# A change to a kernel

A Trainium2 kernel in raw Bass. Each change is traced through the code before it is run; then its result is given, and at the end why.

## The inputs

From the reference program:

~~~python
D_MODEL = 1024
BATCH = 1
SEQ = 1024
DEPTH = 1
CONV_WIDTH = 4
RMS_EPS = 1e-6
LRU_WIDTH = D_MODEL
LRU_HEADS = 16
LRU_HEAD_DIM = LRU_WIDTH // LRU_HEADS
LRU_C = 8.0
SSD_INNER = 2 * D_MODEL
SSD_HEAD_DIM = 64
SSD_HEADS = SSD_INNER // SSD_HEAD_DIM
SSD_GROUPS = 4
SSD_HEADS_PER_GROUP = SSD_HEADS // SSD_GROUPS
SSD_STATE = 128
SSD_CHUNK = 128
SSD_CONV_DIM = SSD_INNER + 2 * SSD_GROUPS * SSD_STATE
PEER_HEADS = 8
PEER_KEYS = 128
PEER_EXPERTS = PEER_KEYS * PEER_KEYS
PEER_TOPK = 16
PEER_QUERY_DIM = 256
PEER_HALF = PEER_QUERY_DIM // 2
PEER_TOKEN_BLOCK = 128
IN_DIM = LRU_WIDTH + SSD_INNER + SSD_CONV_DIM + SSD_HEADS + 2 * D_MODEL
kernel_name = 'hybrid_rglru_ssd_peer_block'
~~~

The reference program's inputs, by name, type and shape:

~~~text
x: float32 [1, 1024, 1024]
c: float32 [1, 1024]
w_ada: float32 [1, 1024, 6144]
b_ada: float32 [1, 6144]
norm_pre_mix: float32 [1, 1024]
norm_post_mix: float32 [1, 1024]
norm_pre_ffn: float32 [1, 1024]
norm_post_ffn: float32 [1, 1024]
w_in: float32 [1, 1024, 8224]
lru_conv_w: float32 [1, 4, 1024]
lru_conv_b: float32 [1, 1024]
lru_wa: float32 [1, 16, 64, 64]
lru_ba: float32 [1, 1024]
lru_wx: float32 [1, 16, 64, 64]
lru_bx: float32 [1, 1024]
lru_lambda: float32 [1, 1024]
ssd_conv_w: float32 [1, 4, 3072]
ssd_conv_b: float32 [1, 3072]
ssd_dt_bias: float32 [1, 32]
ssd_a_log: float32 [1, 32]
ssd_d: float32 [1, 32]
ssd_norm_w: float32 [1, 2048]
w_lru_out: float32 [1, 1024, 1024]
w_ssd_out: float32 [1, 2048, 1024]
w_o: float32 [1, 1024, 1024]
peer_wq: float32 [1, 1024, 2048]
peer_sub_keys: float32 [1, 8, 2, 128, 128]
peer_down: float32 [1, 16384, 1024]
peer_up: float32 [1, 16384, 1024]
~~~

## The kernel

This version passes the check below. Parts that the changes do not touch are left out, as marked.

~~~python
from contextlib import ExitStack
import concourse.bass as bass
from concourse import mybir
F32 = mybir.dt.float32
F32R = mybir.dt.float32r
BF16 = mybir.dt.bfloat16
U32 = mybir.dt.uint32
ALU = mybir.AluOpType
ACT = mybir.ActivationFunctionType
AX = mybir.AxisListType
P = 128
T = 1024
TB = T // P
TH = 512
D = 1024
KD = D // P
CW = 4
EPS = 1e-6
LRU_C = 8.0
SI = 2048
SH = 32
SG = 4
SHG = SH // SG
SP_ = SI // SH
XBC = SI + 2 * SG * P
COL_LRU, COL_Z, COL_XBC = 0, D, D + SI
# ... lines 27 to 43 left out
class Machine:
# ... lines 45 to 47 left out
    def sb(self, stack, name, shape, dt=F32):
        return stack.enter_context(self.nc.sbuf_tensor(name, shape, dt))
    def ps(self, stack, name, shape, dt=F32):
        return stack.enter_context(self.nc.psum_tensor(name, shape, dt))
    def kept_sem(self, name):
        return self.stack.enter_context(self.nc.semaphore(name))
    def sem(self, name):
        self.phase_sems.append(self.nc.alloc_semaphore(name))
        return self.phase_sems[-1]
# ... lines 57 to 61 left out
def vectors_and_norm(m, inp, keep):
    nc = m.nc
    with ExitStack() as st:
        rows = m.sb(st, "vec_rows", [P, 3, P])
        x_in = m.sb(st, "x_in", [P, TB, D])
        junk = m.sb(st, "square_out", [P, D])
        w_ada = m.sb(st, "w_ada_sb", [P, 4, KD, TH])
        diag = m.sb(st, "mod_diag", [P, 4, P])
        ssq = m.sb(st, "x_ssq", [P, TB])
        std = m.sb(st, "x_std", [P, TB])
        rstd = m.sb(st, "x_rstd", [P, TB])
        h_full = m.sb(st, "h_full", [P, 2, TH])
# ... lines 74 to 81 stand in the diff
        cols, mod, gate_rows = keep["cols"], keep["mod"], keep["gate_rows"]
        hT = keep["hT"]
        consts_ready = keep["consts_ready"]
# ... lines 85 to 119 left out
        with nc.Block() as block:
            @block.sync
            def _(sp):
# ... lines 123 to 136 left out
                for n in range(FIRST):
                    piece(n)
                    for t in (2 * n, 2 * n + 1):
                        sp.dma_start(x_in[:, t, :], inp["x"][0, t * P:(t + 1) * P, :]).then_inc(x_loaded[t // 2], 16)
                for g, (seg, norm) in enumerate(((2, "norm_post_mix"), (5, "norm_post_ffn"))):
                    sp.dma_start(gate_rows[:, g, :], inp["b_ada"][0, seg * D:(seg + 1) * D].partition_broadcast(P)
                                 ).then_inc(row_vecs_loaded, 16)
                    sp.dma_start(norm_rows[:, g, :], inp[norm][0].partition_broadcast(P)).then_inc(row_vecs_loaded, 16)
# ... lines 145 to 147 left out
            def _(pool):
                pool.memset(ident[:], 0.0).then_inc(consts_set, 1)
                pool.memset(tri[:], 1.0).then_inc(consts_set, 1)
                pool.memset(ones[:], 1.0).then_inc(consts_ready, 1)
                pool.memset(eps[:], EPS).then_inc(consts_ready, 1)
# ... lines 153 to 158 left out
            def _(act):
# ... lines 160 to 162 left out
                for t in range(TB):
                    act.wait_ge(x_loaded[t // 2], 32)
                    act.activation(junk[:], x_in[:, t, :], ACT.Square, accum_out=ssq[:, t:t + 1]).then_inc(ssq_ready, 1)
                    act.wait_ge(ssq_ready, t + 1)
                act.activation(std[:], ssq[:], ACT.Sqrt, bias=eps[:], scale=1.0 / D).then_inc(std_ready, 1)
                for n in range(TURNS):
                    k, half = divmod(n, 2)
                    act.wait_ge(full_ready, n + 1)
                    act.copy(hT[0][:, k, half * TH:(half + 1) * TH], h_full[:, n % 2, :]).then_inc(hi_ready, 1)
            @block.vector
            def _(dve):
# ... lines 174 to 177 left out
                dve.tensor_copy(c_wide[:], c_cols[:].unsqueeze(2).to_broadcast([P, KD, P])).then_inc(c_ready, 1)
# ... lines 179 to 181 left out
                for t in range(TB):
                    dve.tensor_scalar(x_in[:, t, :], x_in[:, t, :], rstd[:, t:t + 1], None, ALU.mult).then_inc(xn_ready, 1)
                def piece(n):
                    i, half = divmod(n, 2)
                    dve.wait_ge(piece_done, n + 1)
                    if i < 4:
                        blocks = slice(half * 4, half * 4 + 4)
                        dve.wait_ge(mod_step, 2 * n)
                        dve.tensor_tensor(diag[:], ps_r[n % 4][:].rearrange("p (a b) -> p a b", b=P),
                                          ident[:].unsqueeze(1).to_broadcast([P, 4, P]), ALU.mult).then_inc(piece_out, 1)
# ... lines 192 to 231 left out
                dve.tensor_tensor(gate_rows[:], gate_rows[:], norm_rows[:], ALU.mult).then_inc(rows_ready, 1)
            @block.tensor
            def _(pe):
                pe.wait_ge(consts_ready, 4)
                pe.wait_ge(vec_loaded, 16 * VECS)
                for t, (row, n) in enumerate(VEC_TILES):
                    if t >= 2:
                        pe.wait_ge(cols_ready, t - 1)
                    pe.transpose(ps_a[t % 2][:, 0:n], rows[0:n, t, :], ident[0:n, 0:n]).then_inc(cols_turned, 1)
# ... lines 241 to 265 left out
def pairs(eng, lo, hi, body):
    assert lo % 2 == 0 and hi % 2 == 0
    if lo == 0:
        body(0, 0)
        body(1, 1)
        lo = 2
    with eng.Fori(lo // 2, hi // 2) as p:
        body(p * 2, 0)
        body(p * 2 + 1, 1)
# ... lines 275 to 280 left out
    for sem in sems:
# ... lines 282 to 284 left out
def project_in(m, inp, keep, scratch):
    nc = m.nc
    N_LRU, N_XBC, N_Z, N_GATE = KD, XBC // P, SI // P, 2 * KD
    B_XBC = N_LRU
    B_Z = B_XBC + N_XBC
# ... lines 290 to 292 left out
    ident, hT, cols, sp_in, sp_out = keep["ident"], keep["hT"], keep["cols"], keep["sp_in"], keep["sp_out"]
    tri_, ones_ = keep["tri"][:], keep["ones"][:]
    with ExitStack() as st:
        w_raw = m.sb(st, "w_raw", [P, 2, KD, P])
        w_hi = m.sb(st, "w_hi", [P, 2, KD, P], F32R)
        w_lo = m.sb(st, "w_lo", [P, 2, KD, P], F32R)
        dt_raw = m.sb(st, "w_dt_raw", [P, KD, SH])
# ... lines 300 to 307 stand in the diff
        w_cur = m.sb(st, "lru_w_cur", [P, 2, P])
        r_, i_, a_ = (m.sb(st, n, [P, T]) for n in ("lru_r", "lru_i", "lru_a"))
        th, v_, sq, ix, hl = (m.sb(st, n, [P, T]) for n in ("lru_tanh", "lru_v", "lru_sqrt", "lru_ix", "lru_h"))
# ... lines 311 to 314 left out
        ps = [m.ps(st, f"p1_{i}", [P, 2, TH]) for i in range(2)]
        ps_g = m.ps(st, "p1_gates", [P, 2, TH])
        ps_dt = m.ps(st, "p1_dt", [P, 512])
        w_loaded = [m.sem(f"w_in_loaded{i}") for i in range(2)]
# ... lines 319 to 324 left out
        conv_step, silu_done = m.sem("conv_step"), m.sem("silu_done")
        stored = [m.sem(f"act_stored{i}") for i in range(2)]
# ... lines 327 to 331 left out
        acs_stored = m.sem("acs_stored")
        def w_in(col, j):
            return inp["w_in"][0, :, bass.ds(j * P + col, P)].rearrange("(k p) n -> p k n", p=P)
        SEGMENTS = ((0, B_XBC, COL_LRU), (B_XBC, B_Z, COL_XBC - B_XBC * P),
                    (B_Z, B_GATE, COL_Z - B_Z * P), (B_GATE, TILES, COL_GATE - B_GATE * P))
        def quads(eng, tile, lru):
            for seg in (2, 3):
                lo, hi, _ = SEGMENTS[seg]
# ... lines 340 to 344 left out
        with nc.Block() as block:
            @block.sync
            def _(sp):
                sp.dma_start(dt_raw[:], inp["w_in"][0, :, COL_DT:COL_DT + SH].rearrange("(k p) n -> p k n", p=P)
                             ).then_inc(small_loaded, 16)
                sp.dma_start(dt_bias[:], inp["ssd_dt_bias"][0].partition_broadcast(P)).then_inc(small_loaded, 16)
                sp.dma_start(a_row[:], inp["ssd_a_log"][0].partition_broadcast(P)).then_inc(a_loaded, 16)
                sp.dma_start(d_row[:], inp["ssd_d"][0].partition_broadcast(P)).then_inc(a_loaded, 16)
                def load(col):
                    def body(i, u):
                        wait_from(sp, lo_done, i - 1)
                        sp.dma_start(w_raw[:, u], w_in(col, i)).then_inc(w_loaded[u], 16)
                    return body
                pairs(sp, 0, B_XBC, load(SEGMENTS[0][2]))
                sp.wait_ge(zeroed, 1)
                for g, name in enumerate(("lru_wa", "lru_wx")):
                    for odd in range(2):
                        at = slice(64 * odd, 64 * odd + 64)
# ... lines 363 to 370 stand in the diff
                pool.memset(w_gate[:], 0.0).then_inc(zeroed, 1)
                pool.memset(pre[:, :, 0:CW - 1], 0.0).then_inc(zeroed, 1)
# ... lines 373 to 376 left out
                def cut(i, u, seg=0):
                    pool.wait_ge(w_loaded[u], of_buffer(i, u) + 16)
                    wait_from(pool, mm_done, i - 1)
                    alone(pool, pool_passed)
                    pool.tensor_copy(w_hi[:, u], w_raw[:, u]).then_inc(hi_done, 1)
                    pool.wait_ge(hi_done, i + 1)
                    pool.tensor_tensor(w_lo[:, u], w_raw[:, u], w_hi[:, u].bitcast(F32), ALU.subtract
# ... lines 384 to 451 left out
            def _(act):
# ... lines 453 to 462 left out
                def conv(i, u, seg):
                    act.wait_ge(mm_done, i + 1)
                    wait_from(act, conv_step, i * 4 - 4)
                    act.copy(pre[:, u, CW - 1:], ps[u][:].rearrange("p h n -> p (h n)")).then_inc(evac_done, 1)
                    if seg == 1:
                        act.wait_ge(conv_step, i * 4 + 4)
                        act.wait_ge(stored[u], of_buffer(i, u) + (16 - 8 * B_XBC))
                        act.activation(fin[:, u], acc[:, u], ACT.Silu).then_inc(silu_done, 1)
                        act.wait_ge(silu_done, i - B_XBC + 1)
                        act.dma_start(scratch["xbc"][bass.ds((i - B_XBC) * P, P), :], fin[:, u]).then_inc(stored[u], 16)
                def direct(i, u, seg):
                    act.wait_ge(mm_done, i + 1)
                    act.wait_ge(stored[u], of_buffer(i, u) + (16 - 8 * B_XBC))
# ... lines 476 to 479 left out
                    act.dma_start(dest[bass.ds((i - SEGMENTS[seg][0]) * P, P), :], fin[:, u]).then_inc(stored[u], 16)
                def lru(j, q):
# ... lines 482 to 499 left out
                    if q == 3:
                        act.wait_ge(scan_done, j + 2)
                        act.dma_start(scratch["y_lru"][bass.ds(j * P, P), :], hl[:]).then_inc(h_stored, 16)
                def decays():
# ... lines 504 to 506 left out
                    act.dma_start(scratch["acs"].rearrange("(q p) t -> p q t", p=P),
                                  hl[:, 0:2 * P].rearrange("p (q t) -> p q t", t=P)).then_inc(acs_stored, 16)
# ... lines 509 to 518 left out
                act.wait_ge(acs_stored, 16)
                quads(act, direct, lru)
                act.wait_ge(h_stored, 16 * (KD + 1))
                act.wait_ge(acs_stored, 16)
                for u in range(2):
                    act.wait_ge(stored[u], 8 * (TILES - B_XBC) + 16)
            @block.vector
            def _(dve):
# ... lines 527 to 550 left out
                def conv(i, u, seg):
# ... lines 552 to 556 left out
                    else:
                        dst = acc[:, u, :]
                        wait_from(dve, silu_done, j - 1)
                    dve.wait_ge(evac_done, i + 1)
                    col = lambda c: cols[:, bass.ds(j + c, 1)]
# ... lines 562 to 581 left out
                pairs(dve, B_XBC + 2, B_Z, lambda i, u: conv(i, u, 1))
                with dve.Fori(0, KD) as j:
# ... lines 584 to 587 left out
                    dve.wait_ge(sqrt_done, j + 1)
                    dve.wait_ge(ix_done, j + 2)
                    dve.tensor_tensor(v_[:], sq[:], ix[:], ALU.mult).then_inc(u_done, 1)
# ... lines 591 to 596 stand in the diff
    W = SHG * SP_
    WT = W // P
    STEPS = CH * SG
    ident, tri, ones = keep["ident"], keep["tri"], keep["ones"]
    d_row, acs_tok = keep["d_row"], keep["acs_tok"]
    by_head = lambda ap: ap.rearrange("p (c h) -> p c h", h=SH)
# ... lines 603 to 608 stand in the diff
        state = m.sb(st, "state", [P, SG, W])
        state_dec = m.sb(st, "state_dec", [P, W])
        xt = m.sb(st, "x_tok", [P, 2, W])
# ... lines 612 to 616 left out
        ell = m.sb(st, "decay_ls", [P, 2, SHG, P])
        mm_ = m.sb(st, "cb_decay", [P, 2, SHG, P])
        yo = m.sb(st, "y_tok", [P, 2, W])
        sq = m.sb(st, "y_sq", [P, 2, W])
        y_ch = m.sb(st, "y_chunk", [P, 2, SI // P, P])
        ss_all = keep["y_squares"]
        ps_x = m.ps(st, "p2_x", [P, 512])
        ps_cb = m.ps(st, "p2_cb", [P, 512])
        ps_o = m.ps(st, "p2_o", [P, 512])
# ... lines 626 to 633 stand in the diff
        state_zero = m.sem("state_zeroed")
        turned = m.sem("ssd_turned")
        off_done, state_mm, y_done, ss_done = m.sem("y_off_done"), m.sem("state_mm"), m.sem("y_done"), m.sem("ss_done")
# ... lines 637 to 642 left out
        by_tile = lambda name: scratch[name].rearrange("(k p) t -> p k t", p=P)
        def heads(ap):
            return ap.rearrange("p (h q) -> p h q", q=SP_)
# ... lines 646 to 651 stand in the diff
            return slice(n % SG * WT, n % SG * WT + WT)
        def loads(c):
            return (c + 1) // 2
        with nc.Block() as block:
            @block.sync
            def _(sp):
# ... lines 658 to 669 stand in the diff
                        sp.wait_ge(yg_done, (c - 1) * SG)
                        sp.wait_ge(ell_done, (c - 1) * SG)
                    sp.dma_start(acs[:, u], scratch["acs"][c * SH:(c + 1) * SH, :].partition_broadcast(P)
                                 ).then_inc(acs_loaded[u], 16)
                    sp.dma_start(xbc[:, u], by_tile("xbc")[:, :, at]).then_inc(loaded[u], 16)
# ... lines 675 to 680 stand in the diff
                    sp.wait_ge(y_stored[u], 8 * CH)
            @block.gpsimd
            def _(pool):
                pool.memset(state[:], 0.0).then_inc(state_zero, 1)
                pool.wait_ge(state_zero, 1)
                for n in range(STEPS):
                    v, g = n % 2, n % SG
# ... lines 688 to 698 left out
                    pool.tensor_tensor(heads(x_d[:, v]), heads(xt[:, v]),
                                       d_row[:, g * SHG:(g + 1) * SHG].unsqueeze(2).to_broadcast([P, SHG, SP_]),
# ... lines 701 to 703 left out
                    pool.tensor_tensor(heads(state_dec[:]), heads(state[:, g]), per_head(dec_chunk, n), ALU.mult
                                       ).then_inc(dec_done, 1)
            @block.tensor
            def _(pe):
# ... lines 708 to 725 stand in the diff
                    g = n % SG
                    if n == 0:
                        pe.wait_ge(state_zero, 1)
                    if n >= SG:
# ... lines 730 to 736 stand in the diff
                    pe.wait_ge(bt_done, n + 1)
                    pe.wait_ge(xdd_done, n + 1)
# ... lines 739 to 744 left out
                    for j in range(WT):
                        pe.matmul(ps_y[:, j * P:(j + 1) * P], yo[:, v, j * P:(j + 1) * P], ident[:],
                                  start=(j == 0), stop=False, is_transpose=True, skip_group_check=True)
                    pe.wait_ge(m_done, n + 1)
                    for h in range(SHG):
# ... lines 750 to 753 left out
                def squares(n):
# ... lines 755 to 757 left out
                    for j in range(WT):
                        mm = pe.matmul(ps_q[:, 0:P], ones[:], sq[:, n % 2, j * P:(j + 1) * P],
                                       start=(j == 0), stop=(j == WT - 1))
# ... lines 761 to 768 left out
                    if n >= 2:
                        squares(n - 2)
# ... lines 771 to 777 stand in the diff
                    c, g = divmod(n, SG)
                    if c == 0:
                        act.wait_ge(first_acs[g], 16)
                    else:
                        act.wait_ge(acs_loaded[c % 2], 16 * loads(c))
                    if n >= 2:
# ... lines 784 to 790 stand in the diff
                    act.activation(ell[:, n % 2], ell[:, n % 2], ACT.Exp, scale=-1.0).then_inc(ell_done, 1)
                def square_of(n):
# ... lines 793 to 795 left out
                    act.activation(sq[:, n % 2].rearrange("p (k t) -> p k t", t=P), y_ch[:, of_chunk(n), tiles(n), :],
                                   ACT.Square).then_inc(sq_done, 1)
                def keep_sum(n):
                    c, g = divmod(n, SG)
# ... lines 800 to 802 left out
                for n in range(STEPS):
# ... lines 804 to 808 left out
                    act.copy(xt[:, v], ps_x[:]).then_inc(xt_done, 1)
# ... lines 810 to 819 left out
            def _(dve):
                def add_up(n):
# ... lines 822 to 825 left out
                    dve.tensor_tensor(heads(yo[:, v]), heads(ps_o[:]), per_head(dec_out, n), ALU.mult).then_inc(yo_done, 1)
# ... lines 827 to 837 left out
                def add_state(n):
                    dve.wait_ge(state_mm, n + 1)
                    dve.wait_ge(dec_done, n + 1)
                    dve.tensor_tensor(state[:, n % SG], state_dec[:], ps_s[:], ALU.add).then_inc(state_done, 1)
# ... lines 842 to 849 left out
                def gate(n):
                    c, u = n // SG, of_chunk(n)
                    if c == 0:
                        dve.wait_ge(first_z, 16)
# ... lines 854 to 859 left out
                    dve.tensor_tensor(y_ch[:, u, tiles(n), :], ps_y[:].rearrange("p (k t) -> p k t", t=P),
                                      zc[:, u, tiles(n), :], ALU.mult).then_inc(yg_done, 1)
# ... lines 862 to 872 left out
def merge_and_mix(m, inp, keep, scratch):
    nc = m.nc
    KINDS = 1 + SI // D
    STAGES = 2 * KINDS
    TILES = STAGES * KD
    GW = SI // SG
# ... lines 879 to 892 stand in the diff
            junk = m.sb(plain, "pm_square", [P, D])
            xn = m.sb(plain, "x1_normed", [P, D])
            m.sb(plain, "wo_hi_rest", [P, KD, P])
            x1 = m.sb(plain, "x1_sb", [P, 2, D])
        wo_lo = m.sb(st, "w_o_lo", [P, KD, D], F32R)
# ... lines 898 to 918 stand in the diff
        part_done, add_done = m.sem("merge_parts"), m.sem("merge_sums")
        w_o_loaded, w_o_hi, w_o_lo = m.sem("w_o_loaded"), m.sem("w_o_hi_done"), m.sem("w_o_lo_done")
# ... lines 921 to 925 left out
        stored = [m.sem(f"pm_stored{i}") for i in range(2)]
        h_stored = [m.sem(f"h2_stored{i}") for i in range(2)]
        ADDS = 2 * (KINDS - 1) * KD
        def split(b):
            q, n = divmod(b, KD)
# ... lines 931 to 943 left out
        with nc.Block() as block:
            @block.sync
            def _(sp):
                def load_w(b):
                    q, n, half, kind = split(b)
                    w = inp["w_lru_out"][0] if kind == 0 else inp["w_ssd_out"][0, (kind - 1) * D:kind * D, :]
                    if b >= 2:
                        sp.wait_ge(lo_done, b - 1)
                    sp.dma_start(w_raw[:, b % 2], w[:, n * P:(n + 1) * P].rearrange("(k p) n -> p k n", p=P)
                                 ).then_inc(w_loaded[b % 2], 16)
                def load_gate(b):
                    q, n, half, kind = split(b)
                    if b >= 4:
                        sp.wait_ge(part_done, b - 3)
                    row = n * P + min(kind, 1) * D
                    sp.dma_start(gates[:, b % 4], scratch["gates"][row:row + P, half * TH:(half + 1) * TH]
                                 ).then_inc(g_loaded[b % 4], 16)
                def load_y(s):
                    q, n, half, kind = split(s)
                    src = scratch["y_lru"] if kind == 0 else scratch["y_ssd"]
                    row = n * P + (0 if kind == 0 else (kind - 1) * D)
                    if s >= KD + 4:
                        sp.wait_ge(y_lo_done, s - 3)
                    sp.dma_start(y_raw[:, s % 4], src[row:row + P, half * TH:(half + 1) * TH]).then_inc(y_loaded[s % 4], 16)
                def load_w_o(k):
                    if k == 0:
                        sp.wait_ge(y_lo_done, KD)
                    sp.dma_start(wo_raw[:, k, :], inp["w_o"][0, k * P:(k + 1) * P, :]).then_inc(w_o_loaded, 16)
                def load_x(t):
# ... lines 973 to 985 stand in the diff
                        load_w(b + 2)
                    for s in prepared_in(b):
                        if s + 4 < TILES:
                            load_y(s + 4)
                    if b + 4 < TILES:
                        load_gate(b + 4)
# ... lines 992 to 995 left out
                for t in range(TB):
                    sp.wait_ge(x1_done, t + 1)
                    sp.dma_start(scratch["x1"][t * P:(t + 1) * P, :], x1[:, t % 2]).then_inc(stored[t % 2], 16)
# ... lines 999 to 1001 left out
                    sp.dma_start(scratch["h2"].rearrange("(k p) t -> p k t", p=P)[:, :, t * P:(t + 1) * P],
                                 h2[:, t % 2]).then_inc(h_stored[t % 2], 16)
                for u in range(2):
                    sp.wait_ge(stored[u], 8 * TB)
                    sp.wait_ge(h_stored[u], 8 * TB)
            @block.gpsimd
            def _(pool):
                pool.memset(eps[:], EPS).then_inc(eps_set, 1)
                def cut(b):
# ... lines 1011 to 1013 left out
                    pool.tensor_tensor(w_lo[:, b % 2], w_raw[:, b % 2], w_hi[:, b % 3].bitcast(F32), ALU.subtract
                                       ).then_inc(lo_done, 1)
                def cut_w_o(k):
                    pool.wait_ge(w_o_hi, k + 1)
                    pool.tensor_tensor(wo_lo[:, k, :], wo_raw[:, k, :], wo_hi[:, k, :].bitcast(F32), ALU.subtract
# ... lines 1019 to 1023 left out
                cut_w_o(KD - 1)
            @block.scalar
            def _(act):
# ... lines 1027 to 1033 stand in the diff
                            act.wait_ge(y_loaded[s % 4], 16 * ((s - KD) // 4 + 1))
                        else:
                            act.wait_ge(y_normed, (q - 1 - half) * KD + n + 1)
# ... lines 1037 to 1040 left out
                def cut(b):
                    act.wait_ge(w_loaded[b % 2], 16 * (b // 2 + 1))
                    if b >= 3:
                        act.wait_ge(mm_done, b - 2)
                    act.copy(w_hi[:, b % 3], w_raw[:, b % 2]).then_inc(hi_done, 1)
                def roots(half):
                    p = rstd[:, :, half * TH:(half + 1) * TH]
                    act.activation(p, p, ACT.Sqrt, bias=eps[:], scale=1.0 / GW).then_inc(root_done, 1)
                def cut_w_o(k):
# ... lines 1050 to 1052 left out
                    act.copy(wo_hi[:, k, :], wo_raw[:, k, :]).then_inc(w_o_hi, 1)
                def cut_merged(t):
                    act.wait_ge(add_done, ADDS // 2 if t < TB // 2 else ADDS)
                    if t == 0:
                        act.wait_ge(y_lo_done, TILES)
                    elif t < 5:
                        act.wait_ge(mm_done, TILES)
# ... lines 1060 to 1067 stand in the diff
                for s in range(2, KD):
                    high(s)
                act.wait_ge(eps_set, 1)
# ... lines 1071 to 1085 left out
                for t in range(TB):
                    for which in range(2):
# ... lines 1088 to 1094 left out
                        act.activation(junk[:], src, ACT.Square, accum_out=stat[:, t, which, 0:1]).then_inc(ssq_done, 1)
                        act.wait_ge(ssq_done, s + 1)
                        act.activation(stat[:, t, which, 1:2], stat[:, t, which, 0:1], ACT.Sqrt, bias=eps[:],
                                       scale=1.0 / D).then_inc(std_done, 1)
# ... lines 1099 to 1109 left out
            def _(dve):
# ... lines 1111 to 1116 left out
                def norm(s):
                    q, n, half, kind = split(s)
                    if kind:
# ... lines 1120 to 1122 left out
                        dve.wait_ge(rstd_done, half * SG + group + 1)
# ... lines 1124 to 1131 left out
                def gate(b):
                    q, n, half, kind = split(b)
                    into = acc[:, n, half * TH:(half + 1) * TH]
                    dve.wait_ge(g_loaded[b % 4], 16 * (b // 4 + 1))
                    dve.wait_ge(mm_done, b + 1)
                    if kind == 0:
                        dve.tensor_tensor(into, ps[b % 2][:], gates[:, b % 4], ALU.mult).then_inc(part_done, 1)
                    else:
                        if adds_before(b):
                            dve.wait_ge(add_done, adds_before(b))
                        dve.tensor_tensor(part, ps[b % 2][:], gates[:, b % 4], ALU.mult).then_inc(part_done, 1)
# ... lines 1143 to 1163 left out
                for t in range(TB):
                    for which in range(2):
                        dve.wait_ge(std_done, 2 * t + which + 1)
                        dve.reciprocal(stat[:, t, which, 2:3], stat[:, t, which, 1:2]).then_inc(rec_done, 1)
                        dve.wait_ge(rec_done, 2 * t + which + 1)
                        if which == 0:
                            if t >= 2:
                                dve.wait_ge(stored[t % 2], 16 * (t // 2))
# ... lines 1172 to 1176 left out
                            dve.tensor_tensor(x1[:, t % 2], x1[:, t % 2], x_in[:, t % 2], ALU.add).then_inc(x1_done, 1)
                            if t + 3 < TB:
                                cut_merged(t + 3)
                        else:
                            if t >= 1:
                                dve.wait_ge(turned, t)
                            dve.tensor_scalar(xn[:], x1[:, t % 2], stat[:, t, 1, 2:3], None, ALU.mult).then_inc(xn_done, 1)
            @block.tensor
            def _(pe):
# ... lines 1186 to 1208 left out
                def mix(t):
# ... lines 1210 to 1316 left out
def queries(m, inp, keep, scratch):
    nc = m.nc
    ident, h2, x_tok = keep["ident"], keep["h2T"], keep["x_tok"]
    row_f, row_g, row_ids, chosen, iota = (keep[n] for n in ("row_f", "row_g", "row_ids", "chosen", "iota_row"))
    with ExitStack() as st:
# ... lines 1322 to 1328 left out
        w_raw = m.sb(st, "wq_raw", [P, 2, KD, P])
# ... lines 1330 to 1344 left out
        w_loaded = [m.sem(f"wq_loaded{i}") for i in range(2)]
# ... lines 1346 to 1353 left out
        with nc.Block() as block:
            @block.sync
            def _(sp):
                def load(n, u):
                    wait_from(sp, lo_done, n - 1)
                    sp.dma_start(w_raw[:, u], inp["peer_wq"][0, :, bass.ds(n * P, P)].rearrange("(k p) n -> p k n", p=P)
                                 ).then_inc(w_loaded[u], 16)
                    if isinstance(n, int) and n == 0:
                        for k in range(KD):
                            sp.dma_start(h_raw[:, k], scratch["h2"][k * P:(k + 1) * P, :]).then_inc(h_loaded[k], 16)
                        sp.dma_start(keys[:], inp["peer_sub_keys"][0].rearrange("h p k d -> k (h p) d")
                                     ).then_inc(keys_loaded, 16)
# ... lines 1366 to 1521 left out
WT = 64
PIECES = 8
def experts_down(m, inp, keep, scratch):
    nc = m.nc
    ident, h2, iota, chosen = keep["ident"], keep["h2T"], keep["iota_row"], keep["chosen"]
    x_tok, row_f, row_g, row_u, row_ids = (keep[n] for n in ("x_tok", "row_f", "row_g", "row_u", "row_ids"))
    STEPS = E1 // 2
    GRANULES = TD // QB
    IN_TILE = WT // QB
# ... lines 1531 to 1533 left out
    with ExitStack() as st:
# ... lines 1535 to 1584 left out
        def pieces_of(n):
            tiles = GRANULES // IN_TILE
# ... lines 1587 to 1591 left out
        with nc.Block() as block:
            @block.sync
            def _(sp):
                def load(n):
                    if n >= 2:
                        sp.wait_ge(turned, n - 1)
                    sp.dma_start(raw[:, n % 2], down[n]).then_inc(loaded[n % 2], 16)
# ... lines 1599 to 1801 left out
QUADS = P // 4
def experts_up(m, inp, keep, scratch, out):
    nc = m.nc
    ident, iota = keep["ident"], keep["iota_row"]
# ... lines 1806 to 1813 left out
    with ExitStack() as st:
# ... lines 1815 to 1827 left out
        acc = keep["y_acc"]
        x1 = up_raw
        stat = m.sb(st, "y_stat", [P, TB, 3])
        eps = m.sb(st, "eps6", [P, 1])
# ... lines 1832 to 1834 left out
        w_loaded = [m.sem(f"weights_loaded{i}") for i in range(2)]
# ... lines 1836 to 1847 left out
        with nc.Block() as block:
            @block.sync
            def _(sp):
# ... lines 1851 to 1860 left out
                for i, t in enumerate(FINISH):
# ... lines 1862 to 1864 left out
                    if i >= 1:
                        b = FINISH[i - 1]
                        sp.wait_ge(summed, i)
                        sp.dma_start(out[0, b * P:(b + 1) * P, :], acc[:, b, :]).then_inc(out_stored, 16)
                b = FINISH[-1]
                sp.wait_ge(summed, TB)
                sp.dma_start(out[0, b * P:(b + 1) * P, :], acc[:, b, :]).then_inc(out_stored, 16)
                sp.wait_ge(out_stored, 16 * TB)
            @block.gpsimd
            def _(pool):
                pool.memset(eps[:], EPS).then_inc(eps_set, 1)
# ... lines 1876 to 1908 left out
            def _(act):
                act.activation(coef[:], row_u[:], ACT.Gelu).then_inc(row_gelu, 1)
                def keep_rows(a):
                    act.wait_ge(quad_done, QUADS * (a + 1))
                    act.copy(acc[:, a, :], ps_r[:].rearrange("p a b -> p (a b)")).then_inc(rows_kept, 1)
# ... lines 1914 to 1931 left out
                for i, t in enumerate(FINISH):
# ... lines 1933 to 1940 left out
                    act.activation(square, acc[:, t, :], ACT.Square, accum_out=stat[:, t, 0:1]).then_inc(ssq, 1)
                    act.wait_ge(ssq, i + 1)
                    act.activation(stat[:, t, 1:2], stat[:, t, 0:1], ACT.Sqrt, bias=eps[:], scale=1.0 / D).then_inc(std, 1)
            @block.vector
            def _(dve):
# ... lines 1946 to 1955 left out
                def spread_rows(n):
                    a, i = divmod(n, QUADS)
                    col = coef_t[:, a].rearrange("p (j i) -> p j i", i=QUADS)[:, :, i:i + 1]
# ... lines 1959 to 1964 left out
                def coefs(g, j):
# ... lines 1966 to 1968 left out
                    dve.wait_ge(w_loaded[u], loads)
# ... lines 1970 to 1990 left out
                def finish(i):
                    t = FINISH[i]
                    dve.wait_ge(std, i + 1)
                    dve.reciprocal(stat[:, t, 2:3], stat[:, t, 1:2]).then_inc(rstd, 1)
# ... lines 1995 to 1999 left out
                    dve.tensor_tensor(acc[:, t, :], acc[:, t, :], x1[:, i % 2], ALU.add).then_inc(summed, 1)
# ... lines 2001 to 2071 left out
def build(nc, inp, out):
    scratch = {}
    for name, shape in (("xbc", [XBC, T]), ("z", [SI, T]), ("gates", [2 * D, T]), ("y_lru", [D, T]), ("y_ssd", [SI, T]), ("acs", [TB * SH, P]),
                        ("x1", [T, D]), ("h2", [D, T]), ("scores", [TB * PH, P, 2, PK]), ("gu", [E1, P, TD]),
                        ("w", [E1, P, TD])):
        scratch[name] = nc.dram_tensor(f"scratch_{name}", shape, F32, kind="Internal").ap()
    with ExitStack() as stack:
        m = Machine(nc, stack)
        keep = {
            "ident": m.sb(stack, "ident", [P, P]),
            "mod": m.sb(stack, "mod", [P, 4, KD]),
            "gate_rows": m.sb(stack, "gate_rows", [P, 2, D]),
            "pool_passed": m.kept_sem("pool_passed"),
            "act_passed": m.kept_sem("act_passed"),
            "dve_passed": m.kept_sem("dve_passed"),
            "consts_ready": m.kept_sem("consts_ready"),
        }
        with ExitStack() as mix:
            keep["cols"] = m.sb(mix, "cols", [P, 272])
            keep["tri"] = m.sb(mix, "tri", [P, P])
            keep["ones"] = m.sb(mix, "ones", [P, P])
            keep["sp_in"] = m.sb(mix, "softplus_in", [P, KD + TB * SH])
            keep["sp_out"] = m.sb(mix, "softplus_out", [P, KD + TB * SH])
            keep["decays"] = m.sb(mix, "decays", [P, 4, KD + TB * SH])
            for i, name in enumerate(("acs_tok", "decay_out", "decay_state", "decay_chunk")):
# ... lines 2097 to 2102 stand in the diff
                m.end_phase()
                project_in(m, inp, keep, scratch)
                m.end_phase()
            keep["y_squares"] = m.sb(mix, "y_squares", [P, SG, T])
            ssd(m, inp, keep, scratch)
            m.end_phase()
            merge_and_mix(m, inp, keep, scratch)
            m.end_phase()
        keep["y_acc"] = m.sb(stack, "y_acc", [P, TB, D])
# ... lines 2112 to 2127 left out
def kernel(**inputs):
# ... lines 2129 to 2133 left out
    arrays, inp = {}, {}
    for name in _INS:
        a = _np.ascontiguousarray(inputs[name])
        arrays[f"in_{name}_dram"] = a
        inp[name] = nc.dram_tensor(f"in_{name}_dram", a.shape, _mybir.dt.from_np(a.dtype), kind="ExternalInput").ap()
# ... lines 2139 to 2143 left out
~~~

## The check

Each version is built for the chip and then run in the instruction-level simulator with its race detector on. The run must end, and the outputs must be finite and agree with the reference within bounds. A version can fail by a data race, a semaphore race, a deadlock, NaN or inf, wrong values, a read of memory that it has not written, or a refusal by the build. The simulator fills memory that was never written with NaN and refuses most reads of bytes that still belong to an earlier tile.

## Change 1, to the kernel above

~~~diff
--- before.py
+++ after.py
@@ -74,8 +74,8 @@
         mult1 = m.sb(st, "mult1", [P, KD])
         eps = m.sb(st, "eps0", [P, 1])
         c_cols = m.sb(st, "c_cols", [P, KD])
-        c_wide = m.sb(st, "c_wide", [P, KD, P])
-        norm_rows = m.sb(st, "norm_rows", [P, 2, D])
+        c_wide = keep["shared"][:, 0:D].rearrange("p (k t) -> p k t", t=P)
+        norm_rows = keep["shared"][:, D:3 * D].rearrange("p (g d) -> p g d", d=D)
         ps_a = [m.ps(st, f"p0_a{i}", [P, 512]) for i in range(4)]
         ps_r = [m.ps(st, f"p0_r{i}", [P, TH]) for i in range(4)]
         ident, tri, ones = keep["ident"], keep["tri"], keep["ones"]
@@ -300,8 +300,8 @@
         dt_hi = m.sb(st, "w_dt_hi", [P, KD, SH], F32R)
         dt_lo = m.sb(st, "w_dt_lo", [P, KD, SH], F32R)
         dt_bias = m.sb(st, "dt_bias", [P, SH])
-        pre = m.sb(st, "conv_in", [P, 2, CW - 1 + T])
-        acc = m.sb(st, "conv_out", [P, 2, T])
+        pre = keep["shared"][:, 0:2 * (CW - 1 + T)].rearrange("p (u t) -> p u t", u=2)
+        acc = keep["shared"][:, 2 * (CW - 1 + T):].rearrange("p (u t) -> p u t", u=2)
         fin = m.sb(st, "act_out", [P, 2, T])
         xl = m.sb(st, "lru_x", [P, KD, T])
         w_gate = m.sb(st, "lru_w", [P, 2, KD, P])
@@ -363,8 +363,17 @@
                         sp.dma_start(w_gate[at, g, :, at],
                                      inp[name][0].rearrange("(j two) a b -> two a j b", two=2)[odd]
                                      ).then_inc(small_loaded, 16)
-                for lo, hi, col in SEGMENTS[1:]:
+                for lo, hi, col in SEGMENTS[1:3]:
                     pairs(sp, lo, hi, load(col))
+                sp.wait_ge(silu_done, N_XBC)
+                for u in range(2):
+                    sp.wait_ge(stored[u], 8 * N_XBC + 16)
+                sp.wait_ge(acs_stored, 16)
+                sp.dma_start(chunk0(keep), scratch["xbc"].rearrange("(k p) t -> p k t", p=P)[:, :, 0:P]
+                             ).then_inc(keep["chunk0_loaded"], 16)
+                sp.dma_start(acs0(keep), scratch["acs"][0:SHG, :].partition_broadcast(P)).then_inc(keep["acs0_loaded"], 16)
+                lo, hi, col = SEGMENTS[3]
+                pairs(sp, lo, hi, load(col))
             @block.gpsimd
             def _(pool):
                 ahead(pool, ix_done)
@@ -591,6 +600,13 @@
                     dve.wait_ge(u_done, j + 2)
                     dve.wait_ge(h_stored, j * 16 + 16)
                     dve.tensor_tensor_scan(hl[:], a_[:], v_[:], 0.0, ALU.mult, ALU.add).then_inc(scan_done, 1)
+def chunk0(keep):
+    return keep["shared"][:, 0:XBC].rearrange("p (k t) -> p k t", t=P)
+def acs0(keep):
+    return keep["shared"][:, XBC:XBC + SHG * P].rearrange("p (h t) -> p h t", t=P)
+def merge_inputs(keep):
+    w, gates = keep["shared"][:, 0:2 * D], keep["shared"][:, 2 * D:4 * D]
+    return w.rearrange("p (u k n) -> p u k n", u=2, n=P), gates.rearrange("p (a t) -> p a t", t=TH)
 def ssd(m, inp, keep, scratch):
     nc = m.nc
     CH = T // P
@@ -603,6 +619,7 @@
     dt_all = by_head(keep["sp_out"][:, KD:])
     dec_out, dec_state, dec_chunk = (by_head(keep[n][:, KD:]) for n in ("decay_out", "decay_state", "decay_chunk"))
     with ExitStack() as st:
+        y_first = m.sb(st, "y_first", [P, KD, TH])
         xbc = m.sb(st, "xbc_chunk", [P, 2, XBC // P, P])
         zc = m.sb(st, "z_chunk", [P, 2, SI // P, P])
         acs = m.sb(st, "acs_rows", [P, 2, SH, P])
@@ -626,8 +643,7 @@
         ps_s = m.ps(st, "p2_s", [P, 512])
         ps_y = m.ps(st, "p2_y", [P, 512])
         ps_q = m.ps(st, "p2_q", [P, 512])
-        first_loaded = [m.sem(f"first_group_loaded{g}") for g in range(SG)]
-        first_acs = [m.sem(f"first_acs_loaded{g}") for g in range(SG)]
+        first_acs = [keep["acs0_loaded"]] + [m.sem(f"first_acs_loaded{g}") for g in range(1, SG)]
         first_z = m.sem("first_z_loaded")
         loaded = [m.sem(f"chunk_loaded{i}") for i in range(2)]
         acs_loaded = [m.sem(f"acs_loaded{i}") for i in range(2)]
@@ -646,6 +662,11 @@
         def per_head(ap, n):
             c, g = divmod(n, SG)
             return ap[:, c, g * SHG:(g + 1) * SHG].unsqueeze(2).to_broadcast([P, SHG, SP_])
+        def chunk(n):
+            return xbc[:, n // SG % 2] if n >= SG else chunk0(keep)
+        def falls(n, h):
+            c, g = divmod(n, SG)
+            return acs[:, c % 2, g * SHG + h, :] if n else acs0(keep)[:, h, :]
         def of_chunk(n):
             return (n // SG) % 2
         def tiles(n):
@@ -658,12 +679,17 @@
                 def store(c):
                     sp.wait_ge(yg_done, c * SG + SG)
                     sp.dma_start(by_tile("y_ssd")[:, :, c * P:(c + 1) * P], y_ch[:, c % 2]).then_inc(y_stored[c % 2], 16)
-                for g in range(SG):
-                    sp.dma_start(xbc[:, 0, tiles(g)], by_tile("xbc")[:, tiles(g), 0:P]).then_inc(first_loaded[g], 16)
-                    sp.dma_start(xbc[:, 0, SI // P + g:XBC // P:SG], by_tile("xbc")[:, SI // P + g:XBC // P:SG, 0:P]
-                                 ).then_inc(first_loaded[g], 16)
-                    if g == 0:
-                        sp.dma_start(zc[:, 0], by_tile("z")[:, :, 0:P]).then_inc(first_z, 16)
+                def load_merge():
+                    w, gates = merge_inputs(keep)
+                    for n in range(KD):
+                        sp.dma_start(y_first[:, n], scratch["y_lru"][n * P:(n + 1) * P, 0:TH]
+                                     ).then_inc(keep["y_first_loaded"], 16)
+                    for b in range(2):
+                        sp.dma_start(w[:, b], inp["w_lru_out"][0][:, b * P:(b + 1) * P].rearrange("(k p) n -> p k n", p=P)
+                                     ).then_inc(keep["wo_loaded"][b], 16)
+                    for b in range(4):
+                        sp.dma_start(gates[:, b], scratch["gates"][b * P:(b + 1) * P, 0:TH]).then_inc(keep["gates_loaded"][b], 16)
+                sp.dma_start(zc[:, 0], by_tile("z")[:, :, 0:P]).then_inc(first_z, 16)
                 for c in range(1, CH):
                     at, u = slice(c * P, (c + 1) * P), c % 2
                     if c >= 2:
@@ -675,6 +701,8 @@
                     sp.dma_start(zc[:, u], by_tile("z")[:, :, at]).then_inc(loaded[u], 16)
                     if c >= 2:
                         store(c - 2)
+                    if c == 3:
+                        load_merge()
                 store(CH - 2)
                 store(CH - 1)
                 for u in range(2):
@@ -708,18 +736,18 @@
                 def turn(n):
                     c, g = divmod(n, SG)
                     u = c % 2
-                    if c == 0:
-                        pe.wait_ge(first_loaded[g], 32)
-                    elif g == 0:
+                    if n == 0:
+                        pe.wait_ge(keep["chunk0_loaded"], 16)
+                    elif c and g == 0:
                         pe.wait_ge(loaded[u], 32 * loads(c))
                     if n >= 1:
                         pe.wait_ge(xt_done, n)
                     for j in range(WT):
-                        pe.transpose(ps_x[:, j * P:(j + 1) * P], xbc[:, u, g * WT + j, :], ident[:])
+                        pe.transpose(ps_x[:, j * P:(j + 1) * P], chunk(n)[:, g * WT + j, :], ident[:])
                     if n >= 1:
                         pe.wait_ge(cb_kept, n)
                         pe.wait_ge(bt_done, n)
-                    b_tile, c_tile = xbc[:, u, SI // P + g, :], xbc[:, u, SI // P + SG + g, :]
+                    b_tile, c_tile = chunk(n)[:, SI // P + g, :], chunk(n)[:, SI // P + SG + g, :]
                     pe.matmul(ps_cb[:, 0:P], b_tile, c_tile, start=True, stop=True, skip_group_check=True)
                     pe.transpose(ps_cb[:, P:2 * P], b_tile, ident[:]).then_inc(turned, 1)
                 def offset(n):
@@ -730,7 +758,7 @@
                         pe.wait_ge(state_done, n - SG + 1)
                     if n >= 1:
                         pe.wait_ge(yo_done, 2 * n - 1)
-                    pe.matmul(ps_o[:], xbc[:, of_chunk(n), SI // P + SG + g, :], state[:, g], start=True, stop=True
+                    pe.matmul(ps_o[:], chunk(n)[:, SI // P + SG + g, :], state[:, g], start=True, stop=True
                               ).then_inc(off_done, 1)
                 def multiply(n):
                     v = n % 2
@@ -771,7 +799,7 @@
                 squares(STEPS - 1)
             @block.scalar
             def _(act):
-                for g in range(SG):
+                for g in range(1, SG):
                     act.dma_start(acs[:, 0, g * SHG:(g + 1) * SHG],
                                   scratch["acs"][g * SHG:(g + 1) * SHG, :].partition_broadcast(P)).then_inc(first_acs[g], 16)
                 def decay(n):
@@ -784,7 +812,7 @@
                         act.wait_ge(m_done, n - 1)
                     for h in range(SHG):
                         at = KD + c * SH + g * SHG + h
-                        fall = act.activation(ell[:, n % 2, h, :], acs[:, c % 2, g * SHG + h, :], ACT.Relu,
+                        fall = act.activation(ell[:, n % 2, h, :], falls(n, h), ACT.Relu,
                                               bias=acs_tok[:, at:at + 1], scale=-1.0)
                     fall.then_inc(fall_done, 1)
                     act.wait_ge(fall_done, n + 1)
@@ -879,14 +907,8 @@
     DH = D // 2
     ident, cols, mod, gate_rows, rstd = (keep[n] for n in ("ident", "cols", "mod", "gate_rows", "y_squares"))
     with ExitStack() as st:
-        acc = m.sb(st, "merged", [P, KD, T])
-        wo_hi = m.sb(st, "w_o_hi", [P, KD, D], F32R)
-        y_odd = m.sb(st, "y_odd", [P, 2, KD, TH], F32R)
-        w_raw = m.sb(st, "wo_raw", [P, 2, KD, P])
-        gates = m.sb(st, "gates_sb", [P, 4, TH])
         part = keep["decays"][:].rearrange("p a b -> p (a b)")[:, 0:TH]
-        stat = m.sb(st, "pm_stat", [P, TB, 2, 3])
-        eps = m.sb(st, "eps2", [P, 1])
+        w_raw, gates = merge_inputs(keep)
         with ExitStack() as plain:
             wo_raw = m.sb(plain, "w_o_raw", [P, KD, D])
             y_raw = m.sb(plain, "y_raw", [P, 4, TH])
@@ -898,21 +920,24 @@
         spare = m.sb(st, "merged_part", [P, 2, KD, P], F32R)
         w_hi = m.sb(st, "wo_hi", [P, 3, KD, P], F32R)
         w_lo = m.sb(st, "wo_lo", [P, 2, KD, P], F32R)
+        acc = m.sb(st, "merged", [P, KD, T])
+        wo_hi = m.sb(st, "w_o_hi", [P, KD, D], F32R)
+        y_odd = m.sb(st, "y_odd", [P, 2, KD, TH], F32R)
+        stat = m.sb(st, "pm_stat", [P, TB, 2, 3])
+        eps = m.sb(st, "eps2", [P, 1])
         y_even = wo_hi[:].rearrange("p k d -> p (k d)").rearrange("p (a k t) -> p a k t", a=2, t=TH)
         y_hi = (y_even[:, 0], y_odd[:, 0])
         y_lo = (y_even[:, 1], y_odd[:, 1])
         first_raw = wo_raw[:].rearrange("p k (b t) -> p (k b) t", t=TH)
         odd = y_odd[:].rearrange("p a k t -> p a (k t)").rearrange("p a (s k t) -> p a s k t", k=KD, t=P)
         block_of = [spare[:]] + [odd[:, :, s] for s in range(4)]
-        x_in = w_raw[:].rearrange("p u k n -> p u (k n)")
-        h2 = gates[:].rearrange("p (u a) t -> p u (a t)", u=2).rearrange("p u (k t) -> p u k t", t=P)
+        x_in = w_raw.rearrange("p u k n -> p u (k n)")
+        h2 = gates.rearrange("p (u a) t -> p u (a t)", u=2).rearrange("p u (k t) -> p u k t", t=P)
         ps = [m.ps(st, f"p3_{j}", [P, TH]) for j in range(2)]
         ps_o = [m.ps(st, f"p3b_o{i}", [P, 2, DH]) for i in range(2)]
         ps_t = m.ps(st, "p3b_t", [P, 2, 4, P])
-        first_loaded = [m.sem(f"y_first_loaded{i}") for i in range(KD)]
         y_loaded = [m.sem(f"y_loaded{i}") for i in range(4)]
-        w_loaded = [m.sem(f"wo_loaded{i}") for i in range(2)]
-        g_loaded = [m.sem(f"gates_loaded{i}") for i in range(4)]
+        w_loaded, g_loaded = keep["wo_loaded"], keep["gates_loaded"]
         eps_set, root_done, rstd_done = m.sem("eps2_set"), m.sem("y_root_done"), m.sem("y_rstd_done")
         y_normed, y_hi_done, y_lo_done = m.sem("y_normed"), m.sem("y_hi_done"), m.sem("y_lo_done")
         hi_done, lo_done, mm_done = m.sem("wo_hi_done"), m.sem("wo_lo_done"), m.sem("merge_mm")
@@ -973,13 +998,8 @@
                     if t < 2:
                         sp.wait_ge(lo_done, TILES)
                     sp.dma_start(x_in[:, t % 2], inp["x"][0, t * P:(t + 1) * P, :]).then_inc(x_loaded[t % 2], 16)
-                for n in range(KD):
-                    sp.dma_start(first_raw[:, n], scratch["y_lru"][n * P:(n + 1) * P, 0:TH]).then_inc(first_loaded[n], 16)
-                load_w(1)
                 for s in range(KD, KD + 4):
                     load_y(s)
-                for b in range(4):
-                    load_gate(b)
                 ys = iter(range(KD + 4, TILES))
                 for b in range(TILES):
                     if b + 2 < TILES:
@@ -1027,7 +1047,7 @@
                 def high(s):
                     q, n, half, kind = split(s)
                     if s < KD:
-                        act.wait_ge(first_loaded[n], 16)
+                        act.wait_ge(keep["y_first_loaded"], 16 * KD)
                         src = first_raw[:, n]
                     else:
                         if kind == 0:
@@ -1060,8 +1080,6 @@
                     else:
                         act.wait_ge(o_done, t - 4)
                     act.copy(block_of[slot(t)][:, 0], acc[:, :, t * P:(t + 1) * P]).then_inc(mg_hi, 1)
-                act.dma_start(w_raw[:, 0], inp["w_lru_out"][0][:, 0:P].rearrange("(k p) n -> p k n", p=P)
-                              ).then_inc(w_loaded[0], 16)
                 high(0)
                 high(1)
                 cut(0)
@@ -2097,6 +2115,11 @@
                 keep[name] = keep["decays"][:, i]
             keep["d_row"] = m.sb(mix, "d_row", [P, SH])
             keep["a_row"] = m.sb(mix, "a_row", [P, SH])
+            keep["shared"] = m.sb(mix, "shared", [P, 2 * (CW - 1 + 2 * T)])
+            keep["chunk0_loaded"], keep["acs0_loaded"] = m.kept_sem("chunk0_loaded"), m.kept_sem("acs0_loaded")
+            keep["y_first_loaded"] = m.kept_sem("y_first_loaded")
+            keep["wo_loaded"] = [m.kept_sem(f"wo_loaded{i}") for i in range(2)]
+            keep["gates_loaded"] = [m.kept_sem(f"gates_loaded{i}") for i in range(4)]
             with ExitStack() as project:
                 keep["hT"] = [m.sb(project, "hT_hi", [P, KD, T], F32R), m.sb(project, "hT_lo", [P, KD, T], F32R)]
                 vectors_and_norm(m, inp, keep)
~~~

### Trace

1. Hunks in order.
- vectors_and_norm: `c_wide` and `norm_rows` become views of `keep["shared"]`.
- project_in: `pre` and `acc` become views of it. The sync queue gets waits, then loads of `chunk0` and `acs0`, before the gate segment.
- New helpers `chunk0`, `acs0`, `merge_inputs`.
- ssd: `y_first` is added, `first_loaded` goes, `first_acs[0]` is the kept semaphore. `chunk(n)` and `falls(n, h)` choose operands. `load_merge` is issued at c == 3. PE and ACT reads move.
- merge_and_mix: allocations are reordered, `w_raw` and `gates` become views, the first loads are removed, and the y wait becomes `16 * KD`.
- build: `shared` and nine kept semaphores.

2. Extents. `shared` has 2*(3+2048) = 4102 floats. `pre` takes 0:2054 and `acc` 2054:4102, which is 2*1024. `c_wide` is 0:1024, `norm_rows` 1024:3072. `chunk0` is 0:3072 = 24*128, `acs0` 3072:4096 = 8*128. In merge, w is 0:2048 = 2*8*128 and gates 2048:4096 = 4*512. All fit. All stay F32, and every new compute operand lies in SBUF with partitions in dim 0.

3. Space, against about 208 KiB.
- Kept tensors before `shared`: 8832 + 1088 + 1024 + 2112 + 4224 + 256 = 17536. With `shared` (16408): 33944. With `y_squares` (16384): 50328.
- Phase 0: 33944 + 65536 (hT) + 1536 + 32768 + 4096 + 65536 + 2048 + 96 + 4096 + 68 = 209724. That is about 3,100 bytes spare, with lines 85 to 119 not printed.
- ssd: 50328 + 16384 + 24576 + 16384 + 32768 + 8192 + 2048 + 4096 + 16384 + 8192 + 16384 = 195736. Lines 612 to 616 are not printed and have about 17,100 bytes of room; three [P, 2, 512] tiles and two [P, 2, 128] tiles would take 14336.
- Merge: 50328 + 98304 + 61440 + 196 = 210268, only 24 bytes above the old total, since 16384 moved out.
- No printed sum exceeds the limit.

4. Can the `chunk0` load overwrite `pre` or `acc` while convolution uses them? `sp.wait_ge(silu_done, N_XBC)` asks for 24. ACT increments it once per xbc tile from `acc`, after `conv_step` >= i*4+4. At 24, tile 31 has been convolved and read, and ACT's earlier copies into `pre` have been consumed. Printed later stages use `fin` and `hl`. A use of `acc` in the omitted lines cannot be judged. Closed by the silu count.

5. Is scratch xbc fully stored when read? The first xbc tile of buffer 0, i=8, waits 64+16-64 = 16, so 16 is the starting count. Twelve stores per buffer bring it to 16+192 = 208, and the new wait is 8*24+16 = 208. Could a Z store fill the count early? `direct(32, 0)` waits 256-48 = 208 before its own store, so 208 can come only from xbc stores. The Trainium skill (DMA page) warns that overlapping DMAs sharing a semaphore can satisfy a partial count; this serialisation excludes that. `acs_stored` at 16 covers scratch acs.

6. Does the new wait block the pipeline? Gate tiles start at 48, and sync stops before them. ACT reaches `act.wait_ge(acs_stored, 16)` before `quads`, so acs is produced before ACT evacuates any Z tile. With two `ps` buffers, nothing there can need a gate tile. The xbc stores need only tiles up to 31. Z loads have been issued already. No cycle appears.

7. First ssd reads. PE at n=0 waits `chunk0_loaded` 16 and then reads `chunk(0)`. For n=1..3 it follows on the same queue, and the data has landed. ACT at n=0 waits `first_acs[0]`, which is `acs0_loaded`, 16. n=1..3 read `acs[:, 0, 8:32]`, loaded by ACT's `range(1, SG)` with their own semaphores. Slots 0:8 of `acs[:, 0]` stay unwritten until c=2, but `falls` avoids them at n=0. At n=4, `chunk` selects `xbc[:, 1]`, after `loaded[1]` >= 32. At n=8, `loaded[0]` >= 32*1: the c=2 pair is that buffer's first on `loaded`.

8. `load_merge` overwrites `chunk0` and `acs0`. At c=3 sync has waited `yg_done` >= 8 and `ell_done` >= 8. `gate(7)` follows PE's step 7, and matmuls complete in program order on the skill's TensorE page, so turn(3) and offset(3) are finished. The last `acs0` read was ACT step 0, before `ell_done` 1. Both the reads and the earlier landing of `chunk0` are therefore ordered before the new writes. Last trip: c=7 issues no further merge load.

9. Merge values. b=0,1 load columns 0:128 and 128:256 of `w_lru_out`, as `load_w` does for kind 0. b=0..3 load gate rows b*128, columns 0:512, as `load_gate` does. Sources y_lru and gates were finished under project_in's closing `h_stored` and `stored` waits. `cut(0)` waits `w_loaded[0]` 16. `load_w(2)` waits `lo_done` 1 and makes 32, which `cut(2)` expects. Gate 4 waits `part_done` 1 and makes 32 on slot 0. Counts persist because these semaphores are kept; the body of `end_phase` is omitted, but `consts_ready` also lives outside the phase list.

10. Who writes `first_raw`? DMA writes `y_first`, the first allocation of ssd's stack after `y_squares`. In merge, `wo_raw` is now the first allocation after the same base. Its flattened first 4096 floats hold n=0..7 of 512 each, the layout of `y_first`. The bytes coincide if the stack allocator reuses the base, as the `plain` block, closed before `wo_lo`, relies on: both groups add to 61440 bytes. The read is under another name than the write; in raw Bass with fixed addresses the bytes are written, and `y_first_loaded` >= 128 covers all eight DMAs. A strict ownership check by name would object; nothing printed shows one for raw tensors.

11. Later writers of that base: `load_w_o(0)` waits `y_lo_done` KD, after the first eight tiles are read. `load_y(8..11)` writes `y_raw`, 32 KiB above, so it misses `y_first`. `x_in` and `h2` are views of `w_raw` and `gates`; `x_in` waits `lo_done` TILES as before.

12. Phase 0 uses of `c_wide[:]` and `norm_rows[:]` are full slices of views and keep shape. Their writers, the DVE copy and the row DMAs, are unchanged. `pre` is memset in the next phase under its new address.

13. Forecast: ordering and counts close everywhere printed. The riskiest access is `first_raw` reading `y_first` across the phase boundary, closed by the matching base and `act.wait_ge(keep["y_first_loaded"], 16 * KD)`. Residual risk is that alias and the tight phase 0 space. A pass is expected.

Verdict before the run: it passes the check (chance of passing: 77 in 100).

### Result

The version read memory that it had not written, or went out of bounds.

~~~text
RuntimeError: Attempt to read data for sbuf tensor w_o_raw (id: 69) accessed memory that's potentially conflicting with
  - y_first (line 49, 
~~~

## Trying a fix

Step 10 named this and dismissed it. `w_o_raw` (id 69) is the reader's tensor; `y_first` with line 49, the return in `sb`, is the bytes' owner; the message is cut there. `first_raw` must read under the writing name; a kept handle supplies that without spending SBUF bytes.

~~~diff
--- before.py
+++ after.py
@@ -620,5 +620,5 @@
     dec_out, dec_state, dec_chunk = (by_head(keep[n][:, KD:]) for n in ("decay_out", "decay_state", "decay_chunk"))
     with ExitStack() as st:
-        y_first = m.sb(st, "y_first", [P, KD, TH])
+        y_first = keep["y_first"] = m.sb(st, "y_first", [P, KD, TH])
         xbc = m.sb(st, "xbc_chunk", [P, 2, XBC // P, P])
         zc = m.sb(st, "z_chunk", [P, 2, SI // P, P])
@@ -929,5 +929,5 @@
         y_hi = (y_even[:, 0], y_odd[:, 0])
         y_lo = (y_even[:, 1], y_odd[:, 1])
-        first_raw = wo_raw[:].rearrange("p k (b t) -> p (k b) t", t=TH)
+        first_raw = keep["y_first"][:]
         odd = y_odd[:].rearrange("p a k t -> p a (k t)").rearrange("p a (s k t) -> p a s k t", k=KD, t=P)
         block_of = [spare[:]] + [odd[:, :, s] for s in range(4)]
~~~

Writer and reader now name one tensor of shape [P, 8, 512], so `first_raw[:, n]` keeps its shape and space totals stay. The handle outlives its stack, as `wo_raw` outlives `plain`; `w_o_raw` takes the bytes only after `load_w_o(0)` has waited `y_lo_done` KD. The remaining risk is a later merge fault that the early stop hid, or a left-out use of `first_raw`. A pass is likely. Chance of passing: 77 in 100.

The patched version passed the check.

The run confirms that the refusal is gone and no later merge fault shows in the simulator; the patched version was not run on a chip. Addresses, data and waits are unchanged, so the patch does not alter what the program does: it only gives the reader the writer's name and quiets the check. It gives up nothing of the change, and the printed code shows no second place to mend.

## Why change 1 failed

The check printed with the kernel says that the simulator "refuses most reads of bytes that still belong to an earlier tile", and the run applies it to raw tensors. Before the change, `sp.dma_start(first_raw[:, n], ...)` wrote through the view that was read. A chip would likely be unharmed: both names share the bytes, and all 128 counts are awaited, which per the Trainium skill's DMA page means the data landed.

The trace in hindsight. Step 10 went wrong. It found the exact place and wrote "A strict ownership check by name would object; nothing printed shows one for raw tensors." The check printed with the kernel exempts no kind of tensor. Step 13 then counted the matching base as closing the access, which settles the address but not the ownership.

Step 10's comparison with the `plain` block was true of the addresses, but it says nothing about ownership. There `wo_lo` reuses the bytes of `wo_raw`, and apart from the reads through `first_raw` the printed accesses write each under its own name before it is read: `wo_raw` by `load_w_o`, `wo_lo` by `cut_w_o`. Step 10 did ask who writes `first_raw` once its load is gone, and its answer, `y_first`, already showed the two names.

The sums in step 3 recount correctly. Of the deciding steps, 5, 8 and 11 hold as far as the lines are printed (the waits at the head of ssd's `gate` and the body of `of_buffer` are left out), and the patched version passes without touching those places.

To carry over. When a write moves to another tensor on the same bytes, check that every later reader of those bytes, up to their next write, reads that tensor, or a view of it. An equal base address and a complete semaphore wait do not satisfy a simulator that tracks which tensor last owned the bytes.
